# A change to a kernel

A Trainium2 kernel in raw Bass. Each change is traced through the code before it is run; then its result is given, and at the end why.

## The inputs

From the reference program:

~~~python
D_MODEL = 1024
BATCH = 1
SEQ = 512
DEPTH = 1
DEC_BATCH = 8
DEC_SEQ = 4
PAST_LEN = 1024
PAGE_SIZE = 128
HEAD_DIM = 64
FOX_HEADS = 8
DSW_HEADS = 8
FOX_W = FOX_HEADS * HEAD_DIM
DSW_W = DSW_HEADS * HEAD_DIM
DSW_WINDOWS = (128, 512, 2048)
DSW_DILATIONS = (1, 4, 16)
DSW_TAPS = DSW_WINDOWS[0] // DSW_DILATIONS[0] + 1
DSW_MAX_WINDOW = max(DSW_WINDOWS)
FFN_HIDDEN = ((8 * D_MODEL + 3 * 256 - 1) // (3 * 256)) * 256
Q_BLOCK = 128
ROPE_THETA = 10000.0
RMS_EPS = 1e-6
SCALE = HEAD_DIM ** -0.5
FORGET_BIAS_BASE = 2.0
IN_SIZES = (FOX_W, FOX_W, FOX_W, FOX_HEADS, DSW_W, DSW_W, DSW_W, D_MODEL, D_MODEL)
IN_COLS = sum(IN_SIZES)
kernel_name = "fox_dilated_window_hybrid_step"
_drawn_inputs = setup_inputs
def setup_inputs(seed: int = 0) -> dict:
    key = jax.random.key(seed)
    ks = iter(jax.random.split(key, 32))
    f32 = jnp.float32
    def nrm(shape, scale=1.0):
        return scale * jax.random.normal(next(ks), shape, f32)
    n_pages = PAST_LEN // PAGE_SIZE
    n_phys = (5 * DEC_BATCH * n_pages + 3) // 4
    win = min(DSW_MAX_WINDOW, PAST_LEN)
    inp = {}
    inp["x_prompt"] = nrm((BATCH, SEQ, D_MODEL))
    inp["x_sample"] = nrm((DEC_BATCH, DEC_SEQ, D_MODEL))
    inp["cache_k_fox"] = nrm((DEPTH, n_phys, PAGE_SIZE, FOX_HEADS, HEAD_DIM))
    inp["cache_v_fox"] = nrm((DEPTH, n_phys, PAGE_SIZE, FOX_HEADS, HEAD_DIM))
    inp["cache_logf_fox"] = jax.nn.log_sigmoid(
        FORGET_BIAS_BASE + 2.0 * jax.random.uniform(next(ks), (DEPTH, n_phys, PAGE_SIZE, FOX_HEADS), f32)
        + nrm((DEPTH, n_phys, PAGE_SIZE, FOX_HEADS), 0.5))
    inp["state_k_dsw"] = nrm((DEPTH, DEC_BATCH, win, DSW_HEADS, HEAD_DIM))
    inp["state_v_dsw"] = nrm((DEPTH, DEC_BATCH, win, DSW_HEADS, HEAD_DIM))
    inp["page_table"] = jax.random.permutation(next(ks), n_phys)[:DEC_BATCH * n_pages].reshape(
        DEC_BATCH, n_pages).astype(jnp.int32)
    inp["norm1_g"] = 1.0 + nrm((DEPTH, D_MODEL), 0.02)
    inp["w_in"] = nrm((DEPTH, D_MODEL, IN_COLS), D_MODEL ** -0.5)
    inp["b_f"] = FORGET_BIAS_BASE + 2.0 * jax.random.uniform(next(ks), (DEPTH, FOX_HEADS), f32)
    inp["q_norm_fox"] = 1.0 + nrm((DEPTH, HEAD_DIM), 0.02)
    inp["k_norm_fox"] = 1.0 + nrm((DEPTH, HEAD_DIM), 0.02)
    inp["q_norm_dsw"] = 1.0 + nrm((DEPTH, HEAD_DIM), 0.02)
    inp["k_norm_dsw"] = 1.0 + nrm((DEPTH, HEAD_DIM), 0.02)
    inp["w_o_fox"] = nrm((DEPTH, FOX_W, D_MODEL), FOX_W ** -0.5)
    inp["w_o_dsw"] = nrm((DEPTH, DSW_W, D_MODEL), DSW_W ** -0.5)
    inp["w_out"] = nrm((DEPTH, D_MODEL, D_MODEL), D_MODEL ** -0.5)
    inp["norm2_g"] = 1.0 + nrm((DEPTH, D_MODEL), 0.02)
    inp["w_gate"] = nrm((DEPTH, D_MODEL, FFN_HIDDEN), D_MODEL ** -0.5)
    inp["w_up"] = nrm((DEPTH, D_MODEL, FFN_HIDDEN), D_MODEL ** -0.5)
    inp["w_down"] = nrm((DEPTH, FFN_HIDDEN, D_MODEL), FFN_HIDDEN ** -0.5)
    return inp
def setup_inputs(seed=0):
    import zlib
    import numpy as np
    out = dict(_drawn_inputs(seed))
    spreads = {}
    factors = {'cache_logf_fox': 3.939,
     'norm1_g': 2.825,
     'q_norm_fox': 8.0,
     'k_norm_fox': 2.821,
     'q_norm_dsw': 8.0,
     'k_norm_dsw': 3.01,
     'norm2_g': 3.91}
    for name, (base, spread) in spreads.items():
        noise = np.random.default_rng([zlib.crc32(name.encode()), seed]).standard_normal(out[name].shape)
        drawn = base * np.exp(spread * noise) if base else spread * noise
        out[name] = __import__('jax').numpy.asarray(drawn.astype(out[name].dtype))
    for name, factor in factors.items():
        out[name] = (out[name] * factor).astype(out[name].dtype)
    return out
~~~

## The kernel

This version passes the check below. Parts that the changes do not touch are left out, as marked.

~~~python
import concourse.bass as bass
from concourse import mybir
from contextlib import ExitStack
D, TP, DB, DS = 1024, 512, 8, 4
TS = DB * DS
T = TP + TS
HALF = T // 2
KT = D // 128
HD, H = 64, 8
W = H * HD
NPAIR = W // 128
FFN, KF = 2816, 22
PAST, PAGE = 1024, 128
NPG = PAST // PAGE
# ... lines 15 to 17 left out
FOX, DSW = 0, 1
NCH = [NPG + 1, 6]
NALL = NCH[0] + NCH[1]
NKF = 3
KD = KF // 2
PASSES = ((0, 0), (0, 1), (1, 0))
COL_F, COL_G = 3 * W, 3 * W + H + 3 * W
BLOCKS = [W, 0, 3 * W + H + W, 3 * W + H, 2 * W, 3 * W + H + 2 * W]
C_ID, C_MEAN, C_ONE, C_TRI, C_NTRI, C_LC, C_COS, C_SIN, C_DM, C_FM = 0, 128, 256, 384, 512, 1408, 1920, 2240, 2560, 2584
C_END = 2588
def program(nc, x_prompt, x_sample, cache_k, cache_v, cache_lf, state_k, state_v, page_table, norm1_g, w_in, b_f,
# ... lines 29 to 32 left out
    ds = bass.ds
    ctx = ExitStack()
    with ctx:
        ctx.enter_context(nc.allow_non_contiguous_dma(reason="small parameter vectors"))
        names = set()
        def sem(name):
            return ctx.enter_context(nc.semaphore(name))
# ... lines 40 to 48 left out
        def put(shape, at=None, part=128):
            n = 1
            for s in shape:
                n *= s
            if at is None:
                at = cur[0]
                cur[0] += n + -n % 8
            assert at + n <= ARENA, (at, n)
            count[0] += 1
            return shaped(nc.alloc_sbuf_tensor_at(f"buffer{count[0]}", [part, n], f32, offset=arena_at + 4 * at)[:, :], shape)
        def put_r(name, shape, at):
            n = 1
            for s in shape:
                n *= s
            assert at + n <= ARENA, (at, n)
            t = nc.alloc_sbuf_tensor_at(name, [128, n], mybir.dt.float32r, offset=arena_at + 4 * at)
            return shaped(t[:, :], shape)
        cp = put([C_END + 4])
        ident = cp[:, C_ID:C_ID + 128]
        mean1 = cp[:, C_MEAN:C_MEAN + 128]
        ones = cp[:, C_ONE:C_ONE + 128]
        tri = cp[:, C_TRI:C_TRI + 128]
# ... lines 71 to 89 left out
        ssum = put([4, 5, H])
        lfx = put([5, H])
        lfe = put([5, H])
        GRat = cur[0]
        lfa = put([5, H])
# ... lines 95 to 101 stand in the diff
        xT = put([KT, T])
        X2at = cur[0]
        put([2 * KT * T + 96])
# ... lines 105 to 151 stand in the diff
        gr = put([2, T], GRat)
        WSD = put_r("wd_split", [2, 2, KD * 128], Z)
        yT = put([2, T], X2at)
        yst = put([2, 5, 128], X2at + 1088)
        bank = [ctx.enter_context(nc.psum_tensor(f"bank{i}", [128, 512], f32)) for i in range(8)]
        def key_slot(ch):
            return ch % NKF if ch < NCH[0] else NKF + ch - NCH[0]
        def key_rows(ch):
# ... lines 160 to 165 stand in the diff
        lay = lambda a: a.rearrange("l b s h d -> (l b) s (h d)")
        kfp_v, vfp_v, kdp_v, vdp_v = [lay(a)[0].rearrange("(t p) n -> p t n", p=128) for a in (kf_p, vf_p, kd_p, vd_p)]
# ... lines 168 to 179 left out
        c_in, p_in, id_in, g_in, f_in = sem("consts_in"), sem("params_in"), sem("ident_in"), sem("norm1_g_in"), sem("wf_in")
# ... lines 181 to 185 left out
        z_init, eps_ok = sem("zeroed"), sem("eps_laid")
        f_ps, lfx_ok, lfe_ok, lf_ok = sem("f_in_psum"), sem("f_biased"), sem("f_act"), sem("logf_ready")
        wq_in = [sem(f"wqkv_in{s}") for s in range(2)]
        wqh_ok, wql_ok = sem("wqkv_hi"), sem("wqkv_lo")
        xh_ok, uh_ok, ah_ok, al_ok = [sem(n) for n in ("xn_hi", "u_hi", "a_hi", "a_lo")]
        z_ps, z_used = sem("z_in_psum"), sem("z_copied")
        zs_ok, zs_sum, zs_std, zs_inv, row_s, row_ok = [sem("row_" + s) for s in ("squared", "summed", "std", "inverse", "step", "done")]
        tr_ps, tr_a, tr_v = sem("qkT_in_psum"), sem("qkT_copied_act"), sem("qkT_copied_dve")
# ... lines 194 to 200 stand in the diff
            "out_rows", "outT_psum", "outT_ready")]
        vf_in, l_in, vd_in = [sem(s) for s in ("vfox_in", "lfox_in", "vdsw_in")]
        k_in = [sem(f"keys_in{s}") for s in range(NKF + NCH[1])]
        w_in_ = [sem(f"w_in{s}") for s in range(4)]
        wh_ok, wl_ok, prod_ps, g_ok = sem("w_hi"), sem("w_lo"), sem("product_halves"), sem("gate_copied")
        cc_ps, cc_ok = sem("sc_in_psum"), sem("sc_ready")
        kt_ps, kt_a, kt_v, ktq = sem("skT_psum"), sem("skT_act"), sem("skT_dve"), sem("skT_used")
        sc_ps, s1_ok, mp_ok, mt_ps, m_col, dg_ok, mb_ps, sub_ok, sp_ok, sum_ok, so_ps, ri_ok, on_ok, ot_ps, sat_ok = [sem("sa_" + n) for n in (
# ... lines 209 to 221 left out
        def _(sp):
# ... lines 223 to 226 left out
            def shift(b):
                sp.dma_start(kds_v[b, 0:PAST - DS], sk_v[b, DS:PAST]).then_inc(cpy, 16)
                sp.dma_start(vds_v[b, 0:PAST - DS], sv_v[b, DS:PAST]).then_inc(cpy, 16)
            for n in range(12):
# ... lines 231 to 233 left out
                sp.dma_start(WQ[:, n % 2], win_v[:, 4 * kh:4 * kh + 4, BLOCKS[blk]:BLOCKS[blk] + W]).then_inc(wq_in[n % 2], 16)
                if n == 1:
                    sp.dma_start(cp[:, C_MEAN:C_END], cpack[:, C_MEAN:C_END]).then_inc(c_in, 16)
# ... lines 237 to 257 stand in the diff
                    if not (first and ch < NKF):
                        sp.wait_ge(kt_ps, b * NALL + (ch - NKF + 1 if ch >= NKF else ch - 8))
                    if ch < NPG:
                        keys(ch, ck_v[ds(page[ch], 1)].rearrange("a g n -> (a g) n"))
                    else:
                        keys(ch, kfs_v[ds(b, 1)].rearrange("a g n -> (a g) n"), DS)
                for n in range(4):
                    if not first:
                        sp.wait_ge(kt_ps, b * NALL - NCH[1] + n + 1)
                    keys(NCH[0] + n, sk_v[ds(b, 1), 512 + 128 * n:640 + 128 * n].rearrange("a g n -> (a g) n"))
                if not first:
                    sp.wait_ge(kt_ps, b * NALL)
# ... lines 270 to 278 stand in the diff
                sp.dma_start(Vf[0:DS, NPG, :], vfs_v[ds(b, 1)].rearrange("a g n -> (a g) n")).then_inc(vf_in, 16)
                if not first:
                    sp.wait_ge(so_ps, 2 * b)
                for n in range(4):
# ... lines 283 to 291 stand in the diff
                elif m < 4:
                    sp.wait_ge(kt_ps, DB * NALL)
                else:
                    sp.wait_ge(wl_ok, 16 + m - 3)
                for k in range(2):
                    sp.dma_start(ring(m % 4)[:, 4 * k:4 * k + 4], wof_v[k][:, :, m * 128:(m + 1) * 128]).then_inc(w_in_[m % 4], 16)
# ... lines 298 to 306 left out
            with sp.Fori(0, KF // 2) as i:
                for s in range(4):
                    sp.wait_ge(wl_ok, 32 + 4 * i + s - 3)
                    sp.dma_start(ring(s), wg_v[s % 2][:, :, ds((2 * i + s // 2) * 128, 128)]).then_inc(w_in_[s], 32)
            for n in range(2, 16):
                m, kh = n // 2, n % 2
                sp.wait_ge(dl_ok, n - 1)
# ... lines 314 to 321 stand in the diff
            nc.gpsimd.memset(Qs, 0.0).then_inc(z_init, 1)
            nc.gpsimd.memset(lfx, 0.0).then_inc(z_init, 1)
            nc.gpsimd.memset(ssum, 1.0).then_inc(z_init, 1)
            nc.gpsimd.memset(ssq, 1.0).then_inc(pad_ok, 1)
            nc.gpsimd.memset(X2f[:, 2 * KT * T:].bitcast(f32), 0.0).then_inc(pad_ok, 1)
            nc.gpsimd.memset(fT[0:8], 0.0).then_inc(pad_ok, 1)
# ... lines 328 to 330 left out
            pool.dma_start(bf, b_f[0:1, :].to_broadcast([128, H])).then_inc(p_in, 16)
# ... lines 332 to 335 left out
            pool.dma_start(lfs_v.rearrange("b s h -> (b s) h"), lfx[0:TS, 4, :]).then_inc(sts, 16)
            for blk, out_p, out_s in ((0, kfp_v, kfs_v), (2, kdp_v, kds_v)):
# ... lines 338 to 349 stand in the diff
                    pool.dma_start(out_s[:, PAST - DS:PAST, :], vrows[0:TS, 4, k * W:(k + 1) * W]).then_inc(sts, 16)
            pool.wait_ge(tr_a, 8)
            pool.wait_ge(tr_v, 8)
            pool.wait_ge(z_init, 3)
# ... lines 354 to 365 stand in the diff
            for t in (Vf, lfp):
                nc.gpsimd.memset(t[:, NPG, :], 0.0).then_inc(z_init, 1)
            nc.gpsimd.memset(Vd[:, 5, :], 0.0).then_inc(z_init, 1)
            nc.gpsimd.memset(key_rows(NALL - 1), 0.0).then_inc(z_init, 1)
            pool.wait_ge(rb_ok, 2)
            for n in range(16):
                pool.wait_ge(g_ok, 2 * n + 2)
                nc.gpsimd.tensor_tensor(zg[:, n, :], zg[:, n, :], rstd, ALU.mult).then_inc(zn_ok, 1)
        @block.scalar
        def _(act):
# ... lines 376 to 444 left out
            for k in range(2):
                if k == 0:
                    wq_hi(10)
                for t in range(5):
                    P = PT_[t]
                    act.wait_ge(z_ps, 10 * (4 + k) + 5 + t + 1)
                    nc.scalar.activation(vrows[0:P, t, k * W:(k + 1) * W], bank[t][0:P, :], ACT.Copy, scale=rst[0:P, t:t + 1]).then_inc(z_used, 1)
                if k == 0:
                    wq_hi(11)
            act.wait_ge(cT_ps, 1)
# ... lines 455 to 478 stand in the diff
                    nc.scalar.activation(PP[:, u % 2, 0:N], PP[:, u % 2, 0:N], ACT.Exp, bias=negm[:, u % 4],
                                         accum_out=rs[:, u % 4]).then_inc(p_ok, 1)
                if (u - 1) % 2 == 0 and not (first and u < 1):
                    N = 128 * ((u - 1) // 2 + 1)
                    act.wait_ge(pt_ps, 8 * p + u)
                    nc.scalar.copy(PTs[:, 0, 0:N], bank[2][:, 0:N]).then_inc(pt_a, 1)
# ... lines 485 to 537 stand in the diff
            for m in range(8):
                act.wait_ge(zn_ok, m + 9)
                nc.scalar.activation(zg[:, m:m + 9:8, :], zg[:, m:m + 9:8, :], ACT.Sigmoid).then_inc(sg_ok, 1)
            for m in range(8):
                w_hi(18 + m, (18 + m) % 4)
# ... lines 543 to 599 left out
        def _(dve):
# ... lines 601 to 680 left out
            wq_lo(10)
# ... lines 682 to 725 stand in the diff
                    dve.wait_ge(pt_ps, 8 * p + u)
                    V.tensor_copy(PTs[:, 1, 0:N], bank[3][:, 0:N]).then_inc(pt_v, 1)
                if not (first and u < 2):
# ... lines 729 to 732 left out
                    dve.wait_ge(o_ps, n + 1)
# ... lines 734 to 739 stand in the diff
            for u in range(2):
                step(8, u, DSW, last=True)
            hq = lambda a: a.rearrange("p c (h q) -> p c h q", q=DS)
# ... lines 743 to 760 stand in the diff
                            keysT(b + 1, ch)
                dve.wait_ge(cc_ok, b + 1)
                dve.wait_ge(sc_ps, b + 1)
                sc = hq(bank[2][:, 0:NALL * 32].rearrange("p (c n) -> p c n", n=32))
                V.tensor_tensor(hq(S1)[:, part[0]], sc[:, part[0]], cneg.rearrange("p c (h e) -> p c h e", e=1).to_broadcast([128, NCH[0], H, DS]), ALU.add).then_inc(s1_ok, 1)
                V.tensor_tensor(hq(S1)[:, part[1]], sc[:, part[1]], dmask.rearrange("p c (e q) -> p c e q", e=1).to_broadcast([128, NCH[1], H, DS]), ALU.add).then_inc(s1_ok, 1)
                dve.wait_ge(s1_ok, 3 * b + 1)
                V.tensor_tensor(hq(S1)[:, NPG], hq(S1)[:, NPG], fmask.rearrange("p (a q) -> p a q", a=1).to_broadcast([128, H, DS]), ALU.add).then_inc(s1_ok, 1)
                dve.wait_ge(s1_ok, 3 * b + 3)
                for k in range(2):
                    V.reduce_max(mp[:, 32 * k:32 * k + 32], S1[:, part[k]].rearrange("p c n -> p n c"), AX.X).then_inc(mp_ok, 1)
                keys_next(1)
                dve.wait_ge(mt_ps, b + 1)
                if not last:
                    sums_of_logf(b + 1)
                V.reduce_max(mcol[0:64], bank[5][0:64, 0:128], AX.X).then_inc(m_col, 1)
                dve.wait_ge(m_col, b + 1)
                V.tensor_scalar(dg[0:64], ident[0:64, 0:64], mcol[0:64], None, ALU.mult).then_inc(dg_ok, 1)
                dve.wait_ge(mb_ps, b + 1)
                for k in range(2):
                    V.tensor_tensor(S1[:, part[k]], S1[:, part[k]], bank[5][:, 32 * k:32 * k + 32].rearrange("p (a n) -> p a n", a=1).to_broadcast([128, NCH[k], 32]), ALU.subtract).then_inc(sub_ok, 1)
                keys_next(3)
                dve.wait_ge(sp_ok, b + 1)
# ... lines 784 to 790 stand in the diff
                dve.wait_ge(ri_ok, b + 1)
                for k in range(2):
                    i = V.tensor_scalar(onr[:, k, :], bank[4][:, 128 * k:128 * k + 128], ri[:, k:k + 1], None, ALU.mult)
                i.then_inc(on_ok, 1)
                dve.wait_ge(ot_ps, b + 1)
                for k in range(2):
# ... lines 797 to 811 stand in the diff
            for m in range(8):
                c0, b0 = 16 + m, 4 * (m % 2)
                dve.wait_ge(prod_ps, 2 * c0 + 2)
# ... lines 815 to 887 left out
        def _(pe):
            mm = nc.tensor.matmul
# ... lines 890 to 954 left out
            for u in range(16):
# ... lines 956 to 965 left out
                nc.tensor.transpose(bank[b0 + 1][:, 0:TS], rows[0:TS, blk, 4, c * 128:(c + 1) * 128], ident[0:TS, 0:TS]).then_inc(tr_ps, 1)
            pe.wait_ge(cT_sb, 1)
            for h in range(H):
                if h >= 2:
                    pe.wait_ge(cb_sb, h - 1)
                mm(bank[6 + h % 2][:, :], sel[0:8, h, :], negcT[0:8], start=True, stop=True).then_inc(cb_ps, 1)
# ... lines 972 to 977 stand in the diff
                    N = 128 * (i + 1)
# ... lines 979 to 986 stand in the diff
                    pe.wait_ge(p_ok, n + 1)
# ... lines 988 to 993 left out
                if not (first and u < 2):
# ... lines 995 to 1001 left out
                    for c in range(v // 2 + 1):
                        x = mm(bank[4 + v % 2][:, 0:HD], PTs[:, v % 2, c * 128:(c + 1) * 128], vrows[:, c, hcol:hcol + HD], start=(c == 0), stop=(c == v // 2))
                    x.then_inc(o_ps, 1)
                if (u - 3) % 2 == 1 and not (first and u < 4):
# ... lines 1006 to 1014 stand in the diff
            for u in range(2):
                step(8, u, last=True)
            block_out(7, 3)
            pe.wait_ge(at_ok, 32)
            pe.wait_ge(z_init, 9)
            pe.wait_ge(Qs_ok, 4)
# ... lines 1021 to 1032 left out
            def scores(b, ch):
                pe.wait_ge(kt_v if ch % 2 else kt_a, (7 if ch % 2 else 8) * b + ch // 2 + 1)
                k = 0 if ch < NCH[0] else 1
                for c in range(NPAIR):
# ... lines 1037 to 1058 stand in the diff
                    pe.wait_ge(cc_ok, b)
                mm(bank[5][:, 128:200], ntri[:, 384:512], lfp.rearrange("p c h -> p (c h)"), start=True, stop=False)
                for c in range(NPG):
                    x = mm(bank[5][:, 128 + 8 * (c + 1):200].rearrange("p (c h) -> p c h", h=H), ntri[:, 768:896],
                           lfp[:, c:c + 1, :].to_broadcast([128, NPG - c, H]), start=False, stop=(c == NPG - 1))
                x.then_inc(cc_ps, 1)
            def outputs(b, first):
# ... lines 1066 to 1070 left out
                for k in range(2):
                    pe.wait_ge((vf_in, vd_in)[k], 16 * NCH[k] * (b + 1))
                    for ch in range(NCH[k]):
                        for c in range(NPAIR):
# ... lines 1075 to 1108 stand in the diff
            keys_T(0, 0, True)
            keys_T(0, 1, True)
# ... lines 1111 to 1122 stand in the diff
            def merged(m, s, first):
                pe.wait_ge(wl_ok, 16 + m + 1)
# ... lines 1125 to 1226 left out
    for ch in range(6):
# ... lines 1228 to 1237 left out
def kernel(**inputs):
# ... lines 1239 to 1244 left out
    for name, a in [(n, inputs[n]) for n in _INS] + [("cpack", cpack), ("selin", selin)]:
        a = np.ascontiguousarray(a)
        arrays["in_" + name] = a
        args.append(nc.dram_tensor("in_" + name, a.shape, mybir.dt.from_np(a.dtype), kind="ExternalInput").ap())
# ... lines 1249 to 1251 left out
    for i, shape in enumerate(outs):
        args.append(nc.dram_tensor(f"out_{i}", shape, mybir.dt.float32, kind="ExternalOutput").ap())
# ... lines 1254 to 1256 left out
~~~

## The check

Each version is built for the chip and then run in the instruction-level simulator with its race detector on. The run must end, and the outputs must be finite and agree with the reference within bounds. A version can fail by a data race, a semaphore race, a deadlock, NaN or inf, wrong values, a read of memory that it has not written, or a refusal by the build. The simulator fills memory that was never written with NaN and refuses most reads of bytes that still belong to an earlier tile. The race detector takes semaphore waits and drains, with what follows from them, as order. Queue order serves between TensorE's matmuls and transposes, except in the row-tile case below; on another engine it does not order a compute instruction's write after an earlier compute instruction's read, whatever the distance. It also counts as data races, when nothing orders them, two engines on one PSUM bank and 32-partition quadrant, reads included; two matmuls from different row tiles of one tiling mode into one bank and quadrant; and two Pool instructions in which different Q7 cores both read or both write the same 16 partitions, the cores being counted from each operand's start partition. A wait on an engine's compute instruction covers its earlier compute instructions. Most reads of SBUF or PSUM bytes last written under another tensor's name are refused, padding included.

## Change 1, to the kernel above

~~~diff
--- before.py
+++ after.py
@@ -95,7 +95,6 @@
         negcT = put([TP], part=8)
         Qs = put([2, DB, NPAIR, 2, DS])
         mx = put([4, 1])
-        mx2 = put([4, 1])
         negm = put([4, 1])
         rs = put([4, 1])
         rinv = put([4, 1])
@@ -105,47 +104,47 @@
         X2f = put_r("x_split", [2 * KT * T + 96], X2at)
         X2 = X2f[:, 0:2 * KT * T].rearrange("p (a k n) -> p a k n", a=2, k=KT)
         Z = cur[0]
-        WQ = put([2, 4, W], Z)
-        WQs = put_r("wqkv_split", [2, 2, 4, W], Z + 4096)
-        rows = put([4, 5, W], Z + 12288)
-        xrow = put([5, D], Z + 12288)
-        vrows = put([5, 2 * W], Z + 22528)
-        sq = put([2, T], Z + 27648)
-        sqx = put([D], Z + 27648)
-        rt = put([2, W], Z + 28736)
-        wf = put([KT, H], Z + 29760)
-        xgs = put([KT, TS], Z + 29824)
-        dgx = put([5, 128], Z + 30080)
-        fT = put([640], Z + 30720, part=8)
-        qkT = put([16, T], Z)
-        negc = put([H, TP], Z + 12288)
-        ndiag = put([H, 4, 128], Z + 16384)
-        PP = put([2, TP], Z + 20480)
-        PTs = put([2, TP], Z + 21504)
-        Arow = put([2, 128], Z + 32144)
-        AT = put([2, NPAIR, T], Z + 27792)
+        rows = put([4, 5, W], Z)
+        xrow = put([5, D], Z)
+        WQ = put([2, 4, W], Z + 10240)
+        sq = put([2, T], Z + 14336)
+        sqx = put([D], Z + 14336)
+        rt = put([2, W], Z + 15424)
+        WQs = put_r("wqkv_split", [2, 2, 4, W], Z + 16896)
+        vrows = put([5, 2 * W], Z + 25600)
+        wf = put([KT, H], Z + 30720)
+        xgs = put([KT, TS], Z + 30784)
+        dgx = put([5, 128], Z + 31040)
+        fT = put([640], Z + 31680, part=8)
+        qT = put([2 * NPAIR, T], Z + 16896)
+        AT = put([2, NPAIR, T], Z + 16896)
+        kT = put([2 * NPAIR, T], Z + 21248)
+        negc = put([H, TP], Z + 12544)
+        PP = put([2, TP], Z + 2048)
+        PTs = put([2, TP], Z + 3072)
+        Arow = put([2, 128], Z + 30720)
         WR = put([4, 1024], Z)
         WS = put_r("w_split", [2, 2, 1024], Z + 4096)
         zg = put([16, T], Z + 8192)
-        Vf = put([NCH[0], W], Z + 16896)
-        Vd = put([NCH[1], W], Z + 21504)
-        Kr = put([5, W], Z + 24576)
+        Vf = put([NCH[0], W], Z + 21248)
+        Vd = put([NCH[1], W], Z + 25856)
+        Kr = put([5, W], Z + 28928)
         Kx = put([4, W], Z + 2048)
-        lfp = put([NCH[0], H], Z + 27136)
-        cneg = put([NCH[0], H], Z + 27208)
-        mp = put([128], Z + 27280)
-        mcol = put([1], Z + 27408)
-        dg = put([64], Z + 27416)
-        ps_ = put([2, NPAIR, 32], Z + 27480)
-        ri = put([2], Z + 27736)
-        KTs = put([3, W], Z + 32144)
-        S1 = put([NALL, 32], Z + 33680)
-        Ahl = put_r("a_split", [2, 2 * NPAIR, T], Z + 16896)
+        KTs = put([3, W], Z + 31488)
+        S1 = put([NALL, 32], Z + 33024)
+        lfp = put([NCH[0], H], Z + 33504)
+        cneg = put([NCH[0], H], Z + 33576)
+        mp = put([128], Z + 33648)
+        mcol = put([1], Z + 33776)
+        dg = put([64], Z + 33784)
+        ps_ = put([2, NPAIR, 32], Z + 33848)
+        ri = put([2], Z + 34104)
+        Ahl = put_r("a_split", [2, 2 * NPAIR, T], Z + 21248)
         M2 = put_r("m_split", [2, KT, T], Z + 8192)
-        tg = put([2, T], Z + 25600)
-        sq2 = put([2, T], Z + 26688)
+        tg = put([2, T], Z + 29952)
+        sq2 = put([2, T], Z + 31040)
         std2 = rstd
-        tmpM = put([2, T], Z + 32800)
+        tmpM = put([2, T], Z + 32128)
         Hhl = put_r("h_split", [2, KF, T], Z + 8192)
         sg = put([2, T], Z + 32128)
         tmpH = put([T], Z + 33216)
@@ -160,6 +159,16 @@
             n = key_slot(ch)
             return Kr[:, n, :] if n < 5 else Kx[:, n - 5, :]
         TB = (0, 1, 3)
+        GP = 7
+        HALF_STEPS = [0]
+        for e in (4, 5, 4, 5, 4, 5, 4, 5, 4, 5, 4, 5, 5, 5):
+            HALF_STEPS.append(HALF_STEPS[-1] + e)
+        def half_at(t):
+            return max(e for e in range(2 * GP) if HALF_STEPS[e] <= t)
+        def gate_share(t):
+            e = half_at(t)
+            w, o = HALF_STEPS[e + 1] - HALF_STEPS[e], t - HALF_STEPS[e]
+            return e // 2, 24 * (e % 2) + 24 * o // w, 24 * (e % 2) + 24 * (o + 1) // w
         xp_v = x_prompt[0].rearrange("(t p) n -> p t n", p=128)
         xs_v = x_sample.rearrange("b s n -> (b s) n")
         win_v = w_in[0].rearrange("(k p) n -> p k n", p=128)
@@ -194,7 +203,7 @@
         st_k = sem("rows_stored")
         st_lf = sem("logf_stored")
         sts = sem("sample_rows_stored")
-        cT_ps, cT_sb, cb_ps, cb_sb, nd_ok = sem("cT_in_psum"), sem("cT_ready"), sem("c_in_psum"), sem("negc_ready"), sem("ndiag_ready")
+        cT_ps, cT_sb, cb_ps, cb_sb, st_v = sem("cT_in_psum"), sem("cT_ready"), sem("c_in_psum"), sem("negc_ready"), sem("v_rows_stored")
         Qs_ok = sem("Qs_ready")
         s_ps, s_mx, s_nm, p_ok, pt_ps, pt_a, pt_v, o_ps, r_ok, a_ok, at_ps, at_ok = [sem("pa_" + s) for s in (
             "scores", "max_step", "negmax", "probs", "probsT_psum", "probsT_act", "probsT_dve", "out_psum", "recip",
@@ -237,21 +246,27 @@
                     sp.dma_start(wf, win_v[:, :, COL_F:COL_F + H]).then_inc(f_in, 16)
                 if n % 2 and n >= 3:
                     shift(blk - 1)
+            ring = lambda s: WR[:, s].rearrange("p (k n) -> p k n", n=128)
             sp.wait_ge(p_in, 16 * N_PARAM)
-            sp.wait_ge(sts, 16 * 5)
+            sp.wait_ge(tr_ps, 16)
+            sp.wait_ge(st_k, 16 * 4)
+            for n in range(GP + 1):
+                if n >= 2:
+                    sp.wait_ge(wl_ok, n - 1)
+                sp.dma_start(ring(n % 2), win_v[:, :, COL_G + n * 128:COL_G + (n + 1) * 128]).then_inc(w_in_[n % 2], 32)
+            sp.wait_ge(sts, 16 * 3)
+            sp.wait_ge(st_v, 16 * 2)
             sp.wait_ge(at_ok, 32)
             sp.wait_ge(z_init, 9)
-            ring = lambda s: WR[:, s].rearrange("p (k n) -> p k n", n=128)
-            def pages(b, first):
+            def pages(b, s, first):
                 page = [sp.value_load(ptab[0:1, ds(b * NPG + n, 1)], min_val=0, max_val=n_phys - 1) for n in range(NPG)]
                 if not first:
                     sp.wait_ge(cc_ps, b)
                 sp.dma_start(lfp[0:DS, NPG, :], lfs_v[ds(b, 1)].rearrange("a g n -> (a g) n")).then_inc(l_in, 16)
                 for n in range(NPG):
                     sp.dma_start(lfp[:, n, :], cl_v[ds(page[n], 1)].rearrange("a g n -> (a g) n")).then_inc(l_in, 16)
-                if not first:
-                    sp.wait_ge(wl_ok, 2 * b - 1)
-                sp.dma_start(ring(0), win_v[:, :, ds(COL_G + b * 256, 128)]).then_inc(w_in_[0], 32)
+                sp.wait_ge(wl_ok, GP + b)
+                sp.dma_start(ring(s), win_v[:, :, ds(COL_G + (GP + 1) * 128 + b * 128, 128)]).then_inc(w_in_[s], 32)
                 def keys(ch, src, rows=128):
                     sp.dma_start(key_rows(ch)[0:rows], src).then_inc(k_in[key_slot(ch)], 16)
                 for ch in range(NCH[0]):
@@ -270,9 +285,6 @@
                 keys(NALL - 1, kds_v[ds(b, 1), PAST - DS:PAST].rearrange("a g n -> (a g) n"), DS)
                 keys(NALL - 2, sk_v[ds(b, 1), 0:512].rearrange("a (g r) n -> (a g) r n", r=16)[:, 0:4, :])
                 if not first:
-                    sp.wait_ge(wl_ok, 2 * b)
-                sp.dma_start(ring(1), win_v[:, :, ds(COL_G + b * 256 + 128, 128)]).then_inc(w_in_[1], 32)
-                if not first:
                     sp.wait_ge(so_ps, 2 * b - 1)
                 for n in range(NPG):
                     sp.dma_start(Vf[:, n, :], cv_v[ds(page[n], 1)].rearrange("a g n -> (a g) n")).then_inc(vf_in, 16)
@@ -283,9 +295,11 @@
                     sp.dma_start(Vd[:, n, :], sv_v[ds(b, 1), 512 + 128 * n:640 + 128 * n].rearrange("a g n -> (a g) n")).then_inc(vd_in, 16)
                 sp.dma_start(Vd[:, 4, :], sv_v[ds(b, 1), 0:512].rearrange("a (g r) n -> (a g) r n", r=16)[:, 0:4, :]).then_inc(vd_in, 16)
                 sp.dma_start(Vd[0:DS, 5, :], vds_v[ds(b, 1), PAST - DS:PAST].rearrange("a g n -> (a g) n")).then_inc(vd_in, 16)
-            pages(0, True)
-            with sp.Fori(1, DB) as b:
-                pages(b, False)
+            pages(0, 0, True)
+            with sp.Fori(0, (DB - 2) // 2) as i:
+                for s in (1, 0):
+                    pages(2 * i + 2 - s, s, False)
+            pages(DB - 1, 1, False)
             for m in range(8):
                 if m < 2:
                     sp.wait_ge(wl_ok, 16 + m - 1)
@@ -314,8 +328,9 @@
                 sp.dma_start(WDr[:, kh], wd_v[:, KD * kh:KD * kh + KD, m * 128:(m + 1) * 128]).then_inc(wd_in[kh], 16)
             sp.wait_ge(cpy, 16 * 2 * DB)
             sp.wait_ge(st_k, 16 * 4)
+            sp.wait_ge(st_v, 16 * 2)
             sp.wait_ge(st_lf, 16)
-            sp.wait_ge(sts, 16 * 5)
+            sp.wait_ge(sts, 16 * 3)
         @block.gpsimd
         def _(pool):
             nc.gpsimd.memset(epsc, EPS).then_inc(eps_ok, 1)
@@ -338,12 +353,12 @@
                 pool.wait_ge(row_ok, 5 * blk + 5)
                 pool.dma_start(out_p, rows[:, blk, 0:4, :]).then_inc(st_k, 16)
                 if blk == 0:
-                    pool.dma_start(out_s.rearrange("b s n -> (b s) n"), rows[0:TS, blk, 4, :]).then_inc(sts, 16)
+                    pool.dma_start(out_s.rearrange("b s n -> (b s) n"), rows[0:TS, blk, 4, :]).then_inc(st_k, 16)
                 else:
-                    pool.dma_start(out_s[:, PAST - DS:PAST, :], rows[0:TS, blk, 4, :]).then_inc(sts, 16)
+                    pool.dma_start(out_s[:, PAST - DS:PAST, :], rows[0:TS, blk, 4, :]).then_inc(st_k, 16)
             for k, out_p, out_s in ((0, vfp_v, vfs_v), (1, vdp_v, vds_v)):
                 pool.wait_ge(z_used, 5 * (4 + k) + 5)
-                pool.dma_start(out_p, vrows[:, 0:4, k * W:(k + 1) * W]).then_inc(st_k, 16)
+                pool.dma_start(out_p, vrows[:, 0:4, k * W:(k + 1) * W]).then_inc(st_v, 16)
                 if k == 0:
                     pool.dma_start(out_s.rearrange("b s n -> (b s) n"), vrows[0:TS, 4, k * W:(k + 1) * W]).then_inc(sts, 16)
                 else:
@@ -354,12 +369,8 @@
             for k in range(2):
                 for j in range(2):
                     nc.gpsimd.tensor_copy(Qs[64 * j:64 * j + 64, k, :, :, j, :],
-                                          qkT[64 * j:64 * j + 64, 8 + 4 * k:12 + 4 * k, TP:T].rearrange("p c (b q) -> p b c q", q=DS)).then_inc(Qs_ok, 1)
+                                          qT[64 * j:64 * j + 64, 4 * k:4 * k + 4, TP:T].rearrange("p c (b q) -> p b c q", q=DS)).then_inc(Qs_ok, 1)
             pool.wait_ge(Qs_ok, 4)
-            for h in range(H):
-                pool.wait_ge(cb_sb, h + 1)
-                nc.gpsimd.tensor_tensor(ndiag[:, h], negc[:, h].rearrange("p (c n) -> p c n", n=128),
-                                        tri.rearrange("p (a n) -> p a n", a=1).to_broadcast([128, 4, 128]), ALU.add).then_inc(nd_ok, 1)
             pool.wait_ge(at_ok, 32)
             nc.gpsimd.memset(mp, 0.0).then_inc(z_init, 1)
             nc.gpsimd.memset(ps_, 1.0).then_inc(z_init, 1)
@@ -455,24 +466,42 @@
             nc.scalar.copy(negcT[0:8], bank[6][0:8, :]).then_inc(cT_sb, 1)
             for u in range(0, 16, 2):
                 blk, c = u // 4, u % 4
-                dst = qkT[:, 8 * (blk % 2) + 4 * (blk // 2) + c]
+                dst = (kT, qT)[blk % 2][:, 4 * (blk // 2) + c]
                 sc = 1.0 if blk % 2 == 0 else HD ** -0.5
                 act.wait_ge(tr_ps, u + 1)
                 b0 = 2 * (u % 3)
                 nc.scalar.activation(dst[:, 0:TP], bank[b0][:, :], ACT.Copy, scale=sc)
                 nc.scalar.activation(dst[:, TP:T], bank[b0 + 1][:, 0:TS], ACT.Copy, scale=sc).then_inc(tr_a, 1)
-            act.wait_ge(st_k, 16 * 4)
-            act.wait_ge(sts, 16 * 5)
             for h in range(H):
                 act.wait_ge(cb_ps, h + 1)
                 nc.scalar.copy(negc[:, h], bank[6 + h % 2][:, :]).then_inc(cb_sb, 1)
+            def w_hi(c, s, first=False, gates=False):
+                if isinstance(c, int) and c < 16 or gates:
+                    act.wait_ge(w_in_[s], 16 * (c - s) + 32)
+                else:
+                    act.wait_ge(w_in_[s], 8 * (c - s) - 128 + (256 if s < 2 else 0) + 32)
+                if not first:
+                    act.wait_ge(prod_ps, 2 * c - 2)
+                nc.scalar.copy(WS[:, s % 2, 0], WR[:, s]).then_inc(wh_ok, 1)
+            def gate(n, hf, e):
+                act.wait_ge(prod_ps, 2 * n + hf + 1)
+                act.wait_ge(c_in, 16)
+                nc.scalar.copy(zg[:, ds(n, 1), hf * HALF:(hf + 1) * HALF].rearrange("p a n -> p (a n)"),
+                               bank[e][:, 0:HALF]).then_inc(g_ok, 1)
             def outT(p, i):
                 n = 4 * p + i
                 act.wait_ge(at_ps, n + 1)
                 nc.scalar.copy(AT[:, p // 4, p % 4, i * 128:(i + 1) * 128],
-                               bank[6 + i % 2][:, 0:128]).then_inc(at_ok, 1)
+                               bank[6][:, 0:128]).then_inc(at_ok, 1)
+            def gate_parts(t):
+                e = half_at(t)
+                if t and half_at(t - 1) != e:
+                    gate((e - 1) // 2, (e - 1) % 2, 7)
+                if e % 2 == 0 and t == HALF_STEPS[e] + 2:
+                    w_hi(e // 2 + 1, (e // 2 + 1) % 2)
             def step(p, u, first=False, last=False):
                 if not last:
+                    gate_parts(8 * p + u)
                     i = u // 2
                     N = 128 * (i + 1)
                     act.wait_ge(s_nm, 8 * p + u + 1)
@@ -485,53 +514,42 @@
                 if (u - 4) % 2 == 1 and not (first and u < 5):
                     v = (u - 4) % 8
                     outT(p if u >= 4 else p - 1, v // 2)
+            act.wait_ge(st_k, 16 * 4)
+            w_hi(0, 0, True)
             for p in range(8):
                 for u in range(8):
                     step(p, u, first=p == 0)
+            gate(GP - 1, 1, 7)
             for u in (1, 3):
                 outT(7, (u + 4) // 2)
-            def w_hi(c, s, first=False, gates=False):
-                if isinstance(c, int) and c < 16 or gates:
-                    act.wait_ge(w_in_[s], 16 * (c - s) + 32)
-                else:
-                    act.wait_ge(w_in_[s], 8 * (c - s) - 128 + (256 if s < 2 else 0) + 32)
-                if not first:
-                    act.wait_ge(prod_ps, 2 * c - 2)
-                nc.scalar.copy(WS[:, s % 2, 0], WR[:, s]).then_inc(wh_ok, 1)
-            def gate(b, s, hf):
-                act.wait_ge(prod_ps, 4 * b + 2 * s + hf + 1)
-                act.wait_ge(c_in, 16)
-                nc.scalar.copy(zg[:, ds(2 * b + s, 1), hf * HALF:(hf + 1) * HALF].rearrange("p a n -> p (a n)"),
-                               bank[6 + hf][:, 0:HALF]).then_inc(g_ok, 1)
             act.wait_ge(z_init, 9)
             def keysT(b, ch):
                 act.wait_ge(kt_ps, b * NALL + ch + 1)
                 nc.scalar.copy(KTs[:, ch % 3], bank[TB[ch % 3]][:, :]).then_inc(kt_a, 1)
-            def batch(b, first=False, last=False):
+            def batch(b, s, last=False):
                 def keys_next(*chs):
                     for ch in chs:
                         if not last:
                             keysT(b + 1, ch)
-                w_hi(2 * b + 1, 1, first, gates=True)
-                keys_next(0)
-                gate(b, 0, 0)
-                keys_next(2)
+                w_hi(GP + 2 + b, 1 - s, gates=True)
+                keys_next(0, 2)
                 act.wait_ge(sub_ok, 2 * b + 2)
                 nc.scalar.activation(S1, S1, ACT.Exp).then_inc(sp_ok, 1)
-                keys_next(4, 6, 8)
-                gate(b, 0, 1)
-                w_hi(2 * b + 2, 0, gates=True)
-                keys_next(10)
-                gate(b, 1, 0)
-                keys_next(12, 14)
-                gate(b, 1, 1)
-            w_hi(0, 0, True)
+                keys_next(4)
+                gate(GP + 1 + b, 0, 6)
+                keys_next(6, 8, 10, 12, 14)
+                gate(GP + 1 + b, 1, 7)
             for ch in range(0, NALL, 2):
                 keysT(0, ch)
-            batch(0, first=True)
-            with act.Fori(1, DB - 1) as b:
-                batch(b)
-            batch(DB - 1, last=True)
+                if ch == 8:
+                    gate(GP, 0, 6)
+                    w_hi(GP + 1, 0)
+            gate(GP, 1, 7)
+            batch(0, 0)
+            with act.Fori(0, (DB - 2) // 2) as i:
+                for s in (1, 0):
+                    batch(2 * i + 2 - s, s)
+            batch(DB - 1, 1, last=True)
             w_hi(17, 1)
             for k in range(2 * NPAIR):
                 hi(Ahl[:, 0, k], AT[:, k // NPAIR, k % NPAIR], sat_ok, 4 * DB, ah_ok)
@@ -682,44 +700,42 @@
             wq_lo(11)
             for u in range(1, 16, 2):
                 blk, c = u // 4, u % 4
-                dst = qkT[:, 8 * (blk % 2) + 4 * (blk // 2) + c]
+                dst = (kT, qT)[blk % 2][:, 4 * (blk // 2) + c]
                 sc = 1.0 if blk % 2 == 0 else HD ** -0.5
                 dve.wait_ge(tr_ps, u + 1)
                 b0 = 2 * (u % 3)
                 V.tensor_scalar(dst[:, 0:TP], bank[b0][:, :], sc, None, ALU.mult)
                 V.tensor_scalar(dst[:, TP:T], bank[b0 + 1][:, 0:TS], sc, None, ALU.mult).then_inc(tr_v, 1)
-            dve.wait_ge(nd_ok, H)
             dve.wait_ge(cb_sb, H)
+            def w_lo(c, s):
+                dve.wait_ge(wh_ok, c + 1)
+                V.tensor_tensor(WS[:, s % 2, 1], WR[:, s], WS[:, s % 2, 0].bitcast(f32), ALU.subtract).then_inc(wl_ok, 1)
             def step(p, u, kind, first=False, last=False):
                 if not last:
+                    g, t = half_at(8 * p + u), 8 * p + u
+                    if g % 2 == 0 and t == HALF_STEPS[g] + 3:
+                        w_lo(g // 2 + 1, (g // 2 + 1) % 2)
                     i, j, e = u // 2, u % 2, u % 4
                     N = 128 * (i + 1)
                     n = 8 * p + u
                     dve.wait_ge(s_ps, n + 1)
                     if not (first and u < 2):
                         dve.wait_ge(pt_ps, n - 1)
-                    mxs = (14 * p + sum(2 if v >= 2 else 1 for v in range(u))) if kind == FOX else (56 + 8 * (p - 4) + u)
+                    mxs = 16 * p + 2 * u if kind == FOX else 64 + 8 * (p - 4) + u
                     if kind == FOX:
                         h = 2 * p + j
-                        V.tensor_tensor_reduce(PP[:, u % 2, i * 128:N], bank[u % 2][:, i * 128:N],
-                                               ndiag[:, h, i, :],
+                        V.tensor_tensor(bank[u % 2][:, i * 128:N], bank[u % 2][:, i * 128:N], tri, ALU.add).then_inc(s_mx, 1)
+                        mxs = mxs + 1
+                        dve.wait_ge(s_mx, mxs)
+                        V.tensor_tensor_reduce(PP[:, u % 2, 0:N], bank[u % 2][:, 0:N], negc[:, h, 0:N],
                                                1.0, NEG, ALU.add, ALU.max, mx[:, e]).then_inc(s_mx, 1)
                         mxs = mxs + 1
-                        last_mx = mx
-                        if i > 0:
-                            dve.wait_ge(s_mx, mxs)
-                            V.tensor_tensor_reduce(PP[:, u % 2, 0:i * 128], bank[u % 2][:, 0:i * 128],
-                                                   negc[:, h, 0:i * 128],
-                                                   1.0, mx[:, e], ALU.add, ALU.max, mx2[:, e]).then_inc(s_mx, 1)
-                            mxs = mxs + 1
-                            last_mx = mx2
                     else:
                         V.tensor_tensor_reduce(PP[:, u % 2, 0:N], bank[u % 2][:, 0:N], logc[:, (3 - i) * 128:512],
                                                1.0, NEG, ALU.add, ALU.max, mx[:, e]).then_inc(s_mx, 1)
                         mxs = mxs + 1
-                        last_mx = mx
                     dve.wait_ge(s_mx, mxs)
-                    V.tensor_scalar(negm[:, e], last_mx[:, e], -1.0, None, ALU.mult).then_inc(s_nm, 1)
+                    V.tensor_scalar(negm[:, e], mx[:, e], -1.0, None, ALU.mult).then_inc(s_nm, 1)
                 if (u - 1) % 2 == 1 and not (first and u < 1):
                     v = (u - 1) % 8
                     N = 128 * (v // 2 + 1)
@@ -734,6 +750,7 @@
                     if not (first and u < 6):
                         dve.wait_ge(at_ps, (8 * p + u - 2 - v % 2) // 2 - 1)
                     V.tensor_scalar(Arow[:, (v // 2) % 2, 64 * (v % 2):64 * (v % 2) + 64], bank[4 + v % 2][:, 0:HD], rinv[:, v % 4], None, ALU.mult).then_inc(a_ok, 1)
+            w_lo(0, 0)
             for p in range(8):
                 for u in range(8):
                     step(p, u, FOX if p < 4 else DSW, first=p == 0)
@@ -743,18 +760,14 @@
             part = [slice(0, NCH[0]), slice(NCH[0], NALL)]
             def own(k, j):
                 return bank[4][64 * j:64 * j + 64, 128 * k:128 * k + 128].rearrange("p (c x) -> p c x", x=32)[:, :, DS * j:DS * j + DS]
-            def w_lo(c, s):
-                dve.wait_ge(wh_ok, c + 1)
-                V.tensor_tensor(WS[:, s % 2, 1], WR[:, s], WS[:, s % 2, 0].bitcast(f32), ALU.subtract).then_inc(wl_ok, 1)
             dve.wait_ge(z_init, 9)
-            w_lo(0, 0)
             def keysT(b, ch):
                 dve.wait_ge(kt_ps, b * NALL + ch + 1)
                 V.tensor_copy(KTs[:, ch % 3], bank[TB[ch % 3]][:, :]).then_inc(kt_v, 1)
             def sums_of_logf(b):
                 dve.wait_ge(cc_ps, b + 1)
                 V.tensor_copy(cneg, bank[5][:, 128:200].rearrange("p (c h) -> p c h", h=H)).then_inc(cc_ok, 1)
-            def batch(b, last=False):
+            def batch(b, s, last=False):
                 def keys_next(*chs):
                     for ch in chs:
                         if not last:
@@ -784,7 +797,7 @@
                 for k in range(2):
                     V.reduce_sum(ps_[:, k, :, 0:8], S1[:, part[k]].rearrange("p c (a n) -> p a n c", n=8), AX.X).then_inc(sum_ok, 1)
                 keys_next(5)
-                w_lo(2 * b + 1, 1)
+                w_lo(GP + 2 + b, 1 - s)
                 keys_next(7)
                 dve.wait_ge(so_ps, 2 * b + 2)
                 V.reciprocal(ri, bank[5][:, 0:2]).then_inc(ri_ok, 1)
@@ -797,15 +810,16 @@
                     for j in range(2):
                         V.tensor_copy(AT[64 * j:64 * j + 64, k, :, ds(TP + b * DS, DS)], own(k, j)).then_inc(sat_ok, 1)
                 keys_next(9)
-                w_lo(2 * b + 2, 0)
                 keys_next(11, 13)
             sums_of_logf(0)
             for ch in range(1, NALL, 2):
                 keysT(0, ch)
-            batch(0)
-            with dve.Fori(1, DB - 1) as b:
-                batch(b)
-            batch(DB - 1, last=True)
+            w_lo(GP + 1, 0)
+            batch(0, 0)
+            with dve.Fori(0, (DB - 2) // 2) as i:
+                for s in (1, 0):
+                    batch(2 * i + 2 - s, s)
+            batch(DB - 1, 1, last=True)
             w_lo(17, 1)
             for k in range(2 * NPAIR):
                 lo(Ahl[:, 1, k], AT[:, k // NPAIR, k % NPAIR], Ahl[:, 0, k], ah_ok, k + 1, al_ok)
@@ -972,6 +986,27 @@
             pe.wait_ge(tr_a, 8)
             pe.wait_ge(tr_v, 8)
             pe.wait_ge(cb_sb, 8)
+            def gate(s, m, e):
+                hf, p, k = m // 24, m // 8 % 3, m % 8
+                a, b = PASSES[p]
+                x = mm(bank[e][:, 0:HALF], WS[:, s, a, k * 128:(k + 1) * 128], X2[:, b, k, hf * HALF:(hf + 1) * HALF], start=(m % 24 == 0), stop=(m % 24 == 23))
+                if m % 24 == 23:
+                    x.then_inc(prod_ps, 1)
+            def gate_step(t):
+                n, m0, m1 = gate_share(t)
+                for m in range(m0, m1):
+                    if m == 0:
+                        pe.wait_ge(wl_ok, n + 1)
+                    if m % 24 == 0 and (n or m):
+                        pe.wait_ge(g_ok, 2 * n + m // 24)
+                    gate(n % 2, m, 7)
+            def gates(n, s, m0, m1):
+                for m in range(m0, m1):
+                    if m == 0:
+                        pe.wait_ge(wl_ok, n + 1)
+                    if m % 24 == 0:
+                        pe.wait_ge(g_ok, 2 * n + m // 24 - 1)
+                    gate(s, m, 6 + m // 24)
             def step(p, u, first=False, last=False):
                 if not last:
                     i, j = u // 2, u % 2
@@ -979,8 +1014,9 @@
                     n = 8 * p + u
                     if not (first and u < 2):
                         pe.wait_ge(s_nm, n - 1)
-                    mm(bank[u % 2][:, 0:N], qkT[64 * j:64 * j + 64, 8 + p, i * 128:(i + 1) * 128], qkT[64 * j:64 * j + 64, p, 0:N],
+                    mm(bank[u % 2][:, 0:N], qT[64 * j:64 * j + 64, p, i * 128:(i + 1) * 128], kT[64 * j:64 * j + 64, p, 0:N],
                        start=True, stop=True).then_inc(s_ps, 1)
+                    gate_step(n)
                 if not (first and u < 1) and not (last and u > 0):
                     v = (u - 1) % 8
                     n = 8 * p + u - 1
@@ -1006,9 +1042,9 @@
                     block_out(p if u >= 4 else p - 1, ((u - 3) % 8) // 2, first)
             def block_out(p, i, first=False):
                 pe.wait_ge(a_ok, 8 * p + 2 * i + 2)
-                if not (first and i < 2):
-                    pe.wait_ge(at_ok, 4 * p + i - 1)
-                nc.tensor.transpose(bank[6 + i % 2][:, 0:128], Arow[:, i % 2, :], ident).then_inc(at_ps, 1)
+                if not (first and i < 1):
+                    pe.wait_ge(at_ok, 4 * p + i)
+                nc.tensor.transpose(bank[6][:, 0:128], Arow[:, i % 2, :], ident).then_inc(at_ps, 1)
             for p in range(8):
                 for u in range(8):
                     step(p, u, first=p == 0)
@@ -1037,22 +1073,6 @@
                     x = mm(bank[2][:, ch * 32 + c * 8:ch * 32 + c * 8 + 8], KTs[:, ch % 3, c * 128:(c + 1) * 128],
                            Qs[:, k, ds(b, 1), c].rearrange("p a j q -> p (a j q)"), start=True, stop=True)
                 return x
-            def gate_wait(b, s, hf, first):
-                if hf == 0:
-                    pe.wait_ge(wl_ok, 2 * b + s + 1)
-                if not (first and s == 0):
-                    pe.wait_ge(g_ok, 4 * b + 2 * s + hf - 1)
-            def gate(s, n):
-                hf, p, k = n // 24, n // 8 % 3, n % 8
-                a, b = PASSES[p]
-                x = mm(bank[6 + hf][:, 0:HALF], WS[:, s, a, k * 128:(k + 1) * 128], X2[:, b, k, hf * HALF:(hf + 1) * HALF], start=(n % 24 == 0), stop=(n % 24 == 23))
-                if n % 24 == 23:
-                    x.then_inc(prod_ps, 1)
-            def gates(b, n0, n1, first):
-                for n in range(n0, n1):
-                    if n % 24 == 0:
-                        gate_wait(b, n // 48, n // 24 % 2, first)
-                    gate(n // 48, n % 48)
             def sums_of_logf(b, first=False):
                 pe.wait_ge(l_in, 16 * 9 * (b + 1))
                 if not first:
@@ -1075,34 +1095,34 @@
                             x = mm(bank[4][32 * c:32 * c + 8, 128 * k:128 * k + 128], S1[:, ch + k * NCH[0], 8 * c:8 * c + 8],
                                    (Vf, Vd)[k][:, ch, 128 * c:128 * c + 128], start=(ch == 0), stop=(ch == NCH[k] - 1))
                     x.then_inc(so_ps, 1)
-            def batch(b, first=False, last=False):
+            def batch(b, s, first=False, last=False):
+                g = GP + 1 + b
                 if not last:
                     sums_of_logf(b + 1)
                     keys_T(b + 1, 0, False)
                     keys_T(b + 1, 1, False)
-                gates(b, 0, 16, first)
+                gates(g, s, 0, 12)
                 pe.wait_ge(mp_ok, 2 * b + 2)
                 nc.tensor.transpose(bank[5][:, 0:128], mp, ident).then_inc(mt_ps, 1)
-                gates(b, 16, 24, first)
+                gates(g, s, 12, 18)
                 pe.wait_ge(dg_ok, b + 1)
                 mm(bank[5][:, 0:64], ones[0:64], dg[0:64], start=True, stop=True).then_inc(mb_ps, 1)
                 for ch in range(NALL):
                     if not last and ch + 2 < NALL:
                         keys_T(b + 1, ch + 2, False)
                     if ch < 7:
-                        gates(b, 24 + 2 * ch, 26 + 2 * ch, first)
+                        gates(g, s, 18 + 2 * ch, 20 + 2 * ch)
                     else:
-                        gates(b, 64 + 4 * (ch - 7), 68 + 4 * (ch - 7), first)
+                        gates(g, s, 40 + ch - 7, 41 + ch - 7)
                     if not last:
                         x = scores(b + 1, ch)
                     if ch == 6:
                         outputs(b, first)
-                        gates(b, 38, 52, first)
+                        gates(g, s, 32, 40)
                         pe.wait_ge(on_ok, b + 1)
                         for k in range(2):
                             x = nc.tensor.transpose(bank[4][:, k * 128:(k + 1) * 128], onr[:, k, :], ident)
                         x.then_inc(ot_ps, 1)
-                        gates(b, 52, 64, first)
                 if not last:
                     x.then_inc(sc_ps, 1)
             sums_of_logf(0, True)
@@ -1111,12 +1131,14 @@
             for ch in range(NALL):
                 if ch + 2 < NALL:
                     keys_T(0, ch + 2, True)
+                gates(GP, GP % 2, 3 * ch, 3 * ch + (3 if ch < NALL - 1 else 6))
                 x = scores(0, ch)
             x.then_inc(sc_ps, 1)
-            batch(0, first=True)
-            with pe.Fori(1, DB - 1) as b:
-                batch(b)
-            batch(DB - 1, last=True)
+            batch(0, 0, first=True)
+            with pe.Fori(0, (DB - 2) // 2) as i:
+                for s in (1, 0):
+                    batch(2 * i + 2 - s, s)
+            batch(DB - 1, 1, last=True)
             pe.wait_ge(sat_ok, 4 * DB)
             pe.wait_ge(g_ok, 4 * DB)
             pe.wait_ge(al_ok, 2 * NPAIR)
~~~

### Trace

1. Hunks in order.
- Buffers: `mx2` and `ndiag` go. `qkT` splits into `qT` (Z+16896) and `kT` (Z+21248). Most offsets over Z move, and `AT` lies on `qT`.
- Helpers: `GP = 7`, `HALF_STEPS`, `gate_share`.
- Semaphores: `nd_ok` is replaced by `st_v`. `st_k` now counts four row stores, `st_v` two V stores, `sts` three.
- SP: eight gate weights are loaded early through `ring(n % 2)`, then one per batch. Its waits become 4, 2 and 3 stores.
- Pool: the `ndiag` loop goes.
- ACT: the `st_k`/`sts` wait before `negc` goes, and `st_k` is awaited before `w_hi(0)`. Gates run inside `step`.
- DVE: `tri` is added in place in PSUM, followed by one reduce. `w_lo` moves.
- PE: gates run in bank 7 during attention and in banks 6/7 later. `block_out` uses bank 6 only.

2. Extents relative to Z. `rows` 0–10240, `WQ` 10240–14336, `sq` 14336–15424, `rt` 15424–16448, `WQs` 16896–25088, `vrows` 25600–30720. `qT`/`AT` 16896–21248, `kT` 21248–25600, `negc` 12544–16640, `PP` 2048–3072, `PTs` 3072–4096. `Vf` 21248–25856, `Vd` 25856–28928, `Kr` 28928–31488, `KTs` 31488–33024, ending with `ri` at 34106. The old end was `S1` at 33680 + 480 = 34160, so space holds.

3. Does `AT` destroy `qT` too early? `outT(p, i)` writes `AT[:, p//4, p%4, i*128:...]`, which is `qT[:, p]` block i. Its `at_ps` follows the outputs of both heads of that block, hence both score matmuls. Columns TP:T are read by Pool's `Qs` copies; DVE writes them after `z_init` 9, and Pool raises that after waiting `Qs_ok` 4. The alias closes.

4. Does `negc`, now without its store waits, strike live bytes? It covers `WQ`, `sq` and `rt`, no longer `rows`. `cb_ps` is issued on PE after the transposes of all finished rows and after the projections. The rows-related waits and PE's projections are in omitted lines, but the rest of that PE order is printed, and nothing printed contradicts it.

5. `PP` and `WS` cover `rows`, which Pool DMAs read. ACT has `act.wait_ge(st_k, 16 * 4)` before `w_hi(0, 0, True)`, and DVE reaches `PP` only after `w_lo(0, 0)`, which waits `wh_ok` 1. The four row stores (two each for blk 0 and 2) make 64. SP's ring waits `tr_ps` 16 and the same 64. Ordered.

6. Mask arithmetic: for p=0, u=0, `mxs` starts 0 and the waits are 1 and 2. For p=3, u=7 it starts 62, waits 63 and 64. DSW then starts at 64 and waits 65. The in-place add has one PSUM input and writes fp32, which the Trainium skill's PSUM page allows VectorE. PE reuses the bank only after `s_nm`. Values equal the old `negc + tri` on the diagonal.

7. Gate cadence: HALF_STEPS is 0, 4, 9, 13, 18, ... 54, 59, 64. At t=0 gate 0 takes m 0–6. At t=4, e=1, ACT copies half 0 before its probabilities, raising `g_ok` to 1, which PE wants at m=24. At t=56, `w_hi(7, 1)` wants `w_in_[1]` 16·6+32 = 128, from loads 1, 3, 5, 7 at 32 each; load 7 wants `wl_ok` 6. At t=57 `w_lo(7, 1)` follows. `gates(7)` uses 3 per chunk to 42, then 6, ending at 48, and waits `g_ok` 13 and 14. Batch pieces run 0–12, 12–18, 18–32, 32–40, 40–48. Batch 7's `w_hi(16, 0)` wants 288 = 9 loads of 32, the ninth being the two `wof` halves. No cycle appears.

8. `zg[7]` ends at 8192 + 8·544 = 12544, exactly where `negc` begins; gates 8 and up are copied after attention. Bank 6 goes from `outT` to gates behind `at_ok` 32. Both close.

9. The removed ACT wait also covered V stores: the old `st_k` 64 and `sts` 80 included them. Which later writes on `vrows` leaned on it? Pool issues
`pool.dma_start(out_p, vrows[:, 0:4, k * W:(k + 1) * W]).then_inc(st_v, 16)`
and two sample stores on `sts`. The only waits on `st_v` are SP's, before `pages` and at the end. `st_v` is a new name, so no unchanged omitted line can wait for it.

10. Pool then waits `tr_a`, `tr_v`, `z_init` 3, `Qs_ok` 4 and `at_ok` 32, and runs `nc.gpsimd.memset(t[:, NPG, :], 0.0)` on `Vf`. `Vf[:, 8]` is 21248 + 8·512 = 25344 to 25856. The last 256 words are `vrows[:, 0, 0:256]`, source of the `vfp` store. `Vd[:, 5]` is 25856 + 2560 = 28416 to 28928, which is `vrows` words 2816–3328: part of t=2 (columns 768–1023, in the `vdp` store) and of t=3 (columns 0–255, in the `vfp` store).

11. Can `at_ok` 32 imply those DMAs are complete? It comes from ACT, whose wait is now `st_k` 64, the row stores alone. PE matmuls on `vrows` are covered by it, but DMA reads are not. SP waits `st_v` only after its eight ring loads, and its next signals, the page loads, themselves follow `z_init` 9, which these memsets raise. So no chain runs from `st_v` to the memset.

12. Does issue on Pool's own queue serve? The Trainium skill's DMA page says the ordering a kernel author has is the completion semaphore; and the check does not count Pool's queue order for this memset's write after the DMA's earlier read. The stores likely finish long before in time, but nothing orders them, so the accesses race on every schedule.

13. The remaining SP loads into `Vf`, `Vd` and `Kr` follow `sts` 48 and `st_v` 32, so those are closed; the gap is Pool's memsets only.

14. Weighing: arithmetic, semaphore counts, banks and aliasing of attention buffers hold. The fault is the zeroing of `Vf[:, 8]` and `Vd[:, 5]` over `vrows` while its output stores have no awaited completion, since ACT's former wait carried that order. The forecast is a data race reported between the Pool memset and the V-row store DMA.

Verdict before the run: it fails with a data race (chance of passing: 6 in 100).

### Result

The version failed with a data race.

~~~text
RaceCondition: Single-core race (core 0)
WRITE(buffer46_97) without proper synchronization with prior op READ(buffer32_82) that updates v_rows_stored to 16, but this WRITE only waited on v_rows_stored >= 0. The prior op is SDMA packets on SWDGE queue 0 (qPoolDynamic) engines 0,1,2,3,4,5,6,7,8,9,10,11,12,13,14,15 (#14 on engine 0).
Prior Instruction I-1350 :  PL DMACopy wait:S[z_copied]>=25 out=[dt.float32@out_3_set:[[512, 128], [65536, 4], [1, 512]]] in=[dt.float32@buffer32_82_set:[[5120, 128], [1024, 4], [1, 512]]] queue=qPoolDynamic mode=Copy oob_is_err=True cce_op=AluOpType.bypass single_packet=False ant_dge_precooked=False  update:S[v_rows_stored]+=16
Current Instruction I-1366 :  PL Memset out=[dt.float32@buffer46_97_set+4096:[[4608, 128], [1, 512]]] mode=Const constant=0  update:S[zeroed]++1
~~~

## Trying a fix

Step 11 found this: I-1366 is the `Vf[:, NPG, :]` memset on buffer46_97 at offset 4096, and the prior read is the first V store, raising `v_rows_stored` to 16. Pool must await both stores, 32, before its memsets; that also covers `Vd[:, 5, :]`.

~~~diff
--- before.py
+++ after.py
@@ -373,4 +373,5 @@
             pool.wait_ge(Qs_ok, 4)
             pool.wait_ge(at_ok, 32)
+            pool.wait_ge(st_v, 16 * 2)
             nc.gpsimd.memset(mp, 0.0).then_inc(z_init, 1)
             nc.gpsimd.memset(ps_, 1.0).then_inc(z_init, 1)
~~~

Both `vfp` and `vdp` stores add 16 to `st_v`, so 32 means their reads of `vrows` are complete before either memset. The sample stores read words 29696 to 30720 over Z, beyond the end of `Vd` at 28928, so they need no wait here. Neither store depends on what follows the wait, so no cycle arises. The remaining risk is a second fault among the moved buffers; the printed counts and extents show none. Chance of passing: 86 in 100.

The patched version passed the check.

The run confirms that awaiting both V stores ends the reported race, in the simulator, the patched version not having been run on a chip. The patch cures the fault. Standing before the memsets of `mp` and `ps_`, which touch no byte of `vrows`, the wait holds those two back as well. Directly before `for t in (Vf, lfp):` would also serve.

## Why change 1 failed

The Trainium skill's DMA page gives the deciding rule: the completion semaphore orders a DMA before a later engine access that waits for it; the check also takes what follows from such a wait, through other semaphores, as order. Before the change ACT awaited all the key-row and V-row stores ahead of `negc`, so `at_ok` 32 carried their completion to Pool.

Nothing on a chip would enforce the order either; a late store would write zeros into the V output.

The trace in hindsight. The forecast was right, by the right cause. Steps 9 to 11 decided it, and they hold.

Step 4 leaned on left-out lines for other rows-related waits. The pass of the patched version settles, for the simulator only, the gate cadence, aliasing and bank doubts of steps 3 to 8. The `Vd` overlap of step 10 is not in the report; the same wait for 32 orders it too.

To carry over. When a change removes or splits a semaphore wait, list every later access, on any engine, whose order rested on it, directly or through other semaphores. Then check each against the accesses that the wait covered, such as DMA stores, wherever the two share bytes under the new layout and at least one of them writes, or wherever they are a pair that the check counts without that, such as two engines on one PSUM bank and 32-partition quadrant.
